# A change to a kernel

A Trainium2 kernel in Tile. Each change is traced through the code before it is run; then its result is given, and at the end why.

## The inputs

From the reference program:

~~~python
D_MODEL = 1024
BATCH = 1
SEQ = 128
DEPTH = 1
DEC_BATCH = 1
DEC_SEQ = 1024
PAST_LEN = 128
GRID_W = 64
GLA_HEADS = 4
GLA_DK = D_MODEL // 16
GLA_DV = D_MODEL // 8
GLA_LOWRANK = 16
GLA_GATE_NORM = 16.0
HGRN_HEADS = 4
HGRN_EXPAND = D_MODEL // 8
HGRN_DV = D_MODEL // 8
GLA_KW = GLA_HEADS * GLA_DK
GLA_VW = GLA_HEADS * GLA_DV
HGRN_KW = HGRN_HEADS * HGRN_EXPAND
HGRN_VW = HGRN_HEADS * HGRN_DV
IN_SIZES = (GLA_KW, GLA_KW, GLA_VW, GLA_VW, 2 * GLA_LOWRANK, HGRN_KW, 2 * HGRN_KW, HGRN_VW, HGRN_VW)
IN_WIDTH = GLA_KW * 2 + GLA_VW * 2 + 2 * GLA_LOWRANK + HGRN_KW * 3 + HGRN_VW * 2
FFN_HIDDEN = ((8 * D_MODEL // 3 + 127) // 128) * 128
CONV_W = 3
CHUNK = 16
EPS = 1e-6
kernel_name = 'hybrid_gla_hgrn2_diffusion_step'
_drawn_inputs = setup_inputs
def setup_inputs(seed: int = 0) -> dict:
    key = jax.random.key(seed)
    ks = jax.random.split(key, 24)
    n = lambda i, shape: jax.random.normal(ks[i], shape, jnp.float32)
    return {
        'x_prompt': n(0, (BATCH, SEQ, D_MODEL)),
        'x_sample': n(1, (DEC_BATCH, DEC_SEQ, D_MODEL)),
        'state_gla': 0.5 * n(2, (DEC_BATCH, DEPTH, 2, GLA_HEADS, GLA_DK, GLA_DV)),
        'state_hgrn': 0.5 * n(3, (DEC_BATCH, DEPTH, 2, HGRN_HEADS, HGRN_EXPAND, HGRN_DV)),
        'c': n(4, (DEC_BATCH, D_MODEL)),
        'c_ctx': n(5, (D_MODEL,)),
        'w_ada': 0.5 * D_MODEL ** -0.5 * n(6, (DEPTH, D_MODEL, 6 * D_MODEL)),
        'b_ada': 0.02 * n(7, (DEPTH, 6 * D_MODEL)),
        'norm1': 1.0 + 0.02 * n(8, (DEPTH, D_MODEL)),
        'norm2': 1.0 + 0.02 * n(9, (DEPTH, D_MODEL)),
        'w_in': D_MODEL ** -0.5 * n(10, (DEPTH, D_MODEL, IN_WIDTH)),
        'w_gla_up': GLA_LOWRANK ** -0.5 * n(11, (DEPTH, 2, GLA_LOWRANK, GLA_KW)),
        'b_gla': 0.1 * n(12, (DEPTH, 2, GLA_KW)),
        'hgrn_lb': 0.5 * n(13, (DEPTH + 1, 2, HGRN_KW)),
        'gla_norm': 1.0 + 0.02 * n(14, (DEPTH, GLA_DV)),
        'hgrn_norm': 1.0 + 0.02 * n(15, (DEPTH, HGRN_DV)),
        'w_out': D_MODEL ** -0.5 * n(16, (DEPTH, D_MODEL, D_MODEL)),
        'w_ffn_up': D_MODEL ** -0.5 * n(17, (DEPTH, D_MODEL, 2 * FFN_HIDDEN)),
        'ffn_conv': (CONV_W * CONV_W) ** -0.5 * n(18, (DEPTH, CONV_W, CONV_W, 2 * FFN_HIDDEN)),
        'b_ffn_conv': 0.02 * n(19, (DEPTH, 2 * FFN_HIDDEN)),
        'w_ffn_down': FFN_HIDDEN ** -0.5 * n(20, (DEPTH, FFN_HIDDEN, D_MODEL)),
        'final_norm': 1.0 + 0.02 * n(21, (D_MODEL,)),
    }
def setup_inputs(seed=0):
    import zlib
    import numpy as np
    out = dict(_drawn_inputs(seed))
    spreads = {}
    factors = {'state_gla': 8.0,
     'state_hgrn': 7.513,
     'norm2': 8.0,
     'gla_norm': 8.0,
     'hgrn_norm': 8.0,
     'b_ffn_conv': 8.0,
     'final_norm': 2.749}
    for name, (base, spread) in spreads.items():
        noise = np.random.default_rng([zlib.crc32(name.encode()), seed]).standard_normal(out[name].shape)
        drawn = base * np.exp(spread * noise) if base else spread * noise
        out[name] = __import__('jax').numpy.asarray(drawn.astype(out[name].dtype))
    for name, factor in factors.items():
        out[name] = (out[name] * factor).astype(out[name].dtype)
    return out
~~~

## The kernel

This version passes the check below. Parts that the changes do not touch are left out, as marked.

~~~python
from contextlib import ExitStack, nullcontext
from itertools import chain
import concourse.bass as bass
import concourse.tile as tile
from concourse import mybir
from concourse._compat import with_exitstack
F32 = mybir.dt.float32
F32R = mybir.dt.float32r
BF16 = mybir.dt.bfloat16
U8 = mybir.dt.uint8
AF = mybir.ActivationFunctionType
ALU = mybir.AluOpType
PSUM = bass.MemoryType.PSUM
DRAM = bass.MemoryType.DRAM
P = 128
D = 1024
NS = 1024
NT = 1152
NTILE = 9
KT = 8
BL = 384
# ... lines 22 to 27 left out
LB = 32
NROW = 16
# ... lines 30 to 40 left out
def kernel_body(ctx: ExitStack, tc: tile.TileContext, ins, outs, stop=None):
    nc = tc.nc
    y_prompt, y_sample, new_gla, new_hgrn = outs
    def pool(stack, name, bufs, space=None, side=None):
# ... lines 45 to 47 left out
        return stack.enter_context(tc.tile_pool(name=name, bufs=bufs, reuse_waits="tile", **kw))
    mm = nc.tensor.matmul
    anchor = {}
    def after(key):
        return tc.issue_after(anchor[key].ins) if key in anchor else nullcontext()
    def split_lo(eng, out, full, hi):
        return eng.tensor_tensor(out, full, hi.bitcast(F32), op=ALU.subtract)
    const = pool(ctx, "const", 1)
    es_w = ExitStack()
    mixc = pool(es_w, "mixc", 1)
# ... lines 58 to 62 left out
    ident = const.tile([P, P], F32, name="ident")
    mhalf = const.tile([P, 1], F32, name="mhalf")
    nc.gpsimd.memset(mhalf, -0.5)
    one_c = const.tile([P, 1], F32, name="one_c")
# ... lines 67 to 71 left out
    scr_lr = [dram.tile([P, BL], F32, name=f"scr_lr{b}") for b in range(3)]
# ... lines 73 to 86 left out
    def load_w(srcs, shape, eng):
        if slots["fixed"]:
            raw = next_raw()
            hi, lo = slots["fixed"].pop(0)
            slots["fixed"].append((hi, lo))
        else:
            wp = turn("w")
            raw = turn("raw").tile([P] + shape, F32, name="raw", tag="raw")
            hi = wp["h"].tile([P] + shape, F32R, name="wh", tag="wh")
            lo = wp["l"].tile([P] + shape, F32R, name="wl", tag="wl")
# ... lines 97 to 102 left out
        def split():
            nc.scalar.activation(hi, raw, AF.Copy)
            split_lo(eng, lo, raw, hi)
        if slots["hold"]:
            slots["held"].append(split)
        else:
            split()
        return hi, lo
    def split_w_out(f):
        for i, t in enumerate(load_w(w_out[f * P : (f + 1) * P, :], [D], nc.gpsimd)):
            nc.gpsimd.dma_start(scr_wo[f][:, i, :], t.bitcast(F32))
    def reload_w_out(f):
        slots["n"] += 1
        wp = turn("w")
        hi = wp["h"].tile([P, D], F32R, name="wh", tag="wh")
        lo = wp["l"].tile([P, D], F32R, name="wl", tag="wl")
        for i, t in enumerate((hi, lo)):
            nc.sync.dma_start(t.bitcast(F32), scr_wo[f][:, i, :])
        return hi, lo
    def w_cols(wap, c, eng):
        return load_w(wap[:, c : c + P].rearrange("(k p) c -> p k c", p=P), [KT, P], eng)
# ... lines 124 to 139 left out
    w_ada = ins["w_ada"][0]
    seq = []
    def seq_cols(c):
        seq.append((1, lambda: w_cols(w_in, c, nc.gpsimd)))
    def seq_wide(c):
        seq.append((2, lambda: w_wide(w_in, [c], nc.gpsimd)))
    stored = set()
    def seq_w_out(*fs):
        for f in fs:
            stored.add(len(seq))
            seq.append((1, lambda f=f: split_w_out(f)))
# ... lines 151 to 177 left out
    seq.append((1, held_cols))
    n_in = len(seq)
    for f in (0, 1, 2, 7):
        seq.append((1, lambda f=f: reload_w_out(f)))
    seq.append((1, lambda: reload_w_out(0)))
# ... lines 183 to 198 left out
    def seq_product(p):
        for j in range(NPAIR):
            seq.append((1, lambda j=j: load_pair(p, j)))
    for p in (1, 2, 6):
        seq_product(p)
    seq.append((0, lambda: split_prompt()))
    for f in range(NHID):
        seq.append((1, lambda f=f: w_rows(w_down, f, nc.vector)))
    for p in (7, 5, 4, 3):
        seq_product(p)
    pos = {"used": 0, "issued": 0, "got": [], "end": n_in + 3, "slots": 3}
    def prefetch_w(limit=99):
        slots = 0
        k = pos["used"]
        while k < pos["end"] and slots + seq[k][0] <= min(limit, pos["slots"]):
            slots += seq[k][0]
            if k >= pos["issued"]:
                pos["got"].append(seq[k][1]())
                pos["issued"] = k + 1
            k += 1
    def next_w():
        prefetch_w()
        while pos["used"] in stored:
            pos["used"] += 1
            prefetch_w()
        pos["used"] += 1
        return pos["got"][pos["used"] - 1]
    def next_ws(n):
        prefetch_w()
        pos["used"] += n
        return pos["got"][pos["used"] - n : pos["used"]]
    es_ps1 = ExitStack()
    ps_mm = pool(es_ps1, "ps_mm", 2, PSUM)
    ps_lv = pool(es_ps1, "ps_lv", 2, PSUM)
    ps_x = pool(es_ps1, "ps_x", 1, PSUM)
    ps_o = pool(es_ps1, "ps_o", 2, PSUM)
    ps_a = pool(es_ps1, "ps_a", 1, PSUM)
# ... lines 236 to 240 left out
    rowp = pool(es0, "rows", 1)
    wap_ = pool(es0, "wa", 12)
    xp = pool(es0, "x", 3)
    tp = pool(es0, "t", 7)
    crow = rowp.tile([16, P], F32, name="crow")
    nc.sync.dma_start(crow[0:8, :], ins["c_ctx"].rearrange("(k p) -> k p", p=P))
    nc.sync.dma_start(crow[8:16, :], ins["c"].rearrange("o (k p) -> (o k) p", p=P))
    nc.sync.dma_start(ident, ins["ident"])
    modr = {}
    def load_bias(gi, g):
        nc.vector.memset(modr[g], 0.0)
        t = modr[g][:, :]
        pitch = list(t.ap[0])[0]
        for v in range(2):
            dst = bass.AP(t.tensor, t.offset + v * pitch, [[32 * pitch, 4], [1, 512]])
            nc.scalar.dma_start(dst, ins["b_ada"][0, gi * 2048 : (gi + 1) * 2048].rearrange("(j n) -> j n", j=4))
    csil = rowp.tile([16, P], F32, name="csil")
    nc.scalar.activation(csil, crow, AF.Sigmoid)
    nc.vector.tensor_tensor(csil, csil, crow, op=ALU.mult)
    cT = mixc.tile([P, KT, 32], F32, name="cT")
    nc.vector.memset(cT, 0.0)
# ... lines 262 to 280 stand in the diff
            nc.tensor.transpose(pt[:, q, :], modr[g][:, q * P : (q + 1) * P], ident)
        for jj, j in enumerate(js):
            nc.vector.tensor_copy(dst[:, 4 * jj : 4 * jj + 4, :], pt[:, :, 32 * j : 32 * j + 2])
    vrow = rowp.tile([P, P], F32, name="vrow")
    nc.vector.memset(vrow, 0.0)
    r = 0
    col = {}
    for nm, ap, n in (
        ("norm1", ins["norm1"].rearrange("o (k p) -> (o k) p", p=P), 8),
        ("norm2", ins["norm2"].rearrange("o (k p) -> (o k) p", p=P), 8),
        ("b_gla", ins["b_gla"].rearrange("o d (k p) -> (o d k) p", p=P), 4),
        ("lb", ins["hgrn_lb"].rearrange("l d (k p) -> (l d k) p", p=P), 16),
# ... lines 293 to 298 stand in the diff
        r += n
    vcol = const.tile([P, P], F32, name="vcol")
    x_in = {}
    def load_x(t):
        x_in[t] = (xp if t > 5 else wap_).tile([P, D], F32, name="xt", tag="xt" if t > 5 else "wa")
        nc.sync.dma_start(x_in[t], x_src(t))
    def rstd_of(sq_pool, x, tag, junk=None):
        if junk is None:
            junk = sq_pool.tile([P, D], BF16, name="junk", tag="junk" + tag, bufs=1)
        st = sq_pool.tile([P, 2], F32, name="st", tag="st" + tag, bufs=4)
        nc.scalar.activation(junk, x, AF.Square, accum_out=st[:, 0:1])
        nc.vector.tensor_scalar(st[:, 0:1], st[:, 0:1], 1.0 / D, EPS, op0=ALU.mult, op1=ALU.add)
        anchor["pow"] = nc.gpsimd.tensor_tensor(st[:, 1:2], st[:, 0:1], mhalf[:, 0:1], op=ALU.pow)
        return st
# ... lines 313 to 380 stand in the diff
    nc.vector.tensor_tensor(lbt[:, 0, :], l0, l1, op=ALU.max)
    nc.vector.tensor_tensor(lbt[:, 1, :], l0, lbt[:, 0, :], op=ALU.subtract)
    nc.vector.tensor_tensor(lbt[:, 2, :], l1, lbt[:, 0, :], op=ALU.subtract)
    nc.scalar.activation(lbt[:, 1:3, :], lbt[:, 1:3, :], AF.Exp)
    nc.vector.tensor_tensor(lbt[:, 3, :], lbt[:, 1, :], lbt[:, 2, :], op=ALU.add)
    nc.vector.reciprocal(lbt[:, 3, :], lbt[:, 3, :])
    lb_c = mixc.tile([P, 8], F32, name="lb_c")
    om_c = mixc.tile([P, 8], F32, name="om_c")
    nc.vector.tensor_tensor(lb_c, lbt[:, 1, :], lbt[:, 3, :], op=ALU.mult)
    nc.vector.tensor_tensor(om_c, lbt[:, 2, :], lbt[:, 3, :], op=ALU.mult)
    def modulate(g, xns, s, b, hi, lo, psum, tpool, lo_eng, each=None, t_act=(), kts=range(KT)):
        for kt in kts:
            pool_, tag = psum[kt % len(psum)]
            pt = pool_.tile([P, BL], F32, name="x", tag=tag)
            for i in range(3):
                nc.tensor.transpose(pt[:, i * P : (i + 1) * P], xns[i][:, kt * P : (kt + 1) * P], ident)
            t = tpool.tile([P, BL], F32, name="tt", tag="tt")
            parts = [(0, BL, 1)] if g < 2 else [(0, 2 * P, 1), (2 * P, BL, 0)]
            for c0, c1, v in parts:
                if kt in t_act:
                    nc.scalar.activation(
                        t[:, c0:c1], pt[:, c0:c1], AF.Identity, scale=s(kt, v), bias=b(kt, v)
                    )
                    continue
                nc.vector.tensor_scalar(
                    t[:, c0:c1], pt[:, c0:c1], s(kt, v), b(kt, v), op0=ALU.mult, op1=ALU.add
                )
            h_, l_ = hi(kt, g), lo(kt, g)
            for (c0, c1, hp_), (_, _, lp_) in zip(h_, l_):
                nc.scalar.activation(hp_, t[:, c0:c1], AF.Copy)
                split_lo(lo_eng[kt % len(lo_eng)], lp_, t[:, c0:c1], hp_)
            if each is not None:
# ... lines 413 to 427 stand in the diff
        t = new_pj(nm)
# ... lines 429 to 489 stand in the diff
    for j in range(0, P, LB):
        nc.vector.tensor_copy(low_masks[j : j + LB], mraw[j : j + LB, 0:NLOW, j : j + LB])
    es0.close()
    s2 = const.tile([P, KT, 2], F32, name="s2")
    b2 = const.tile([P, KT, 2], F32, name="b2")
    gate1, conv_c, last_head, w_late, again = {}, [], [], {}, {}
    vp = pool(es1, "v", 4)
    fbp = pool(es1, "fb", 2)
    kp = pool(es1, "k", 2)
# ... lines 499 to 508 left out
    def proj_d_steps(w, b, done):
        hi, lo = w
        ps = ps_mm.tile([P, BL], F32, name="mm", tag="mm")
        n = 0
        for kt in range(KT):
            for a, h in ((hi, h1h), (hi, h1l), (lo, h1h)):
                anchor["fill"] = mm(ps, a[:, kt, :], h[kt][b], start=(n == 0), stop=(n == 23))
                n += 1
            if kt == KT - 1:
                done(ps)
            yield 3 * BL
    def proj_t_steps(w, t, done):
        ps = ps_mm.tile([P, 2 * P], F32, name="mm", tag="mm")
        ts_ = slice(t % 3 * P, (t % 3 + 1) * P)
        n = 0
        for kt in range(KT):
            hi, lo = w[kt // 4]
            for h, a in ((h1h, hi), (h1h, lo), (h1l, hi)):
                anchor["fill"] = mm(
                    ps, h[kt][t // 3][:, ts_], a[:, kt % 4, :], start=(n == 0), stop=(n == 23)
                )
                n += 1
            if kt == KT - 1:
                done(ps)
            yield 3 * 2 * P
    def cols_steps(into, nm, scale=1.0):
        w = next_w()
        for b in ORDER:
            def done(ps, b=b):
                into[b] = evac(ps, nm, scale)
            yield from proj_d_steps(w, b, done)
    def v_steps(into):
        w = next_w()
        vs = [vp.tile([P, NTILE, P], F32, name="v", tag="v") for _ in range(2)]
        into.extend(vs)
        for t in T_ORDER:
            def done(ps, t=t):
                for i in range(2):
                    nc.scalar.activation(vs[i][:, t, :], ps[:, i * P : (i + 1) * P], AF.Copy)
            yield from proj_t_steps(w, t, done)
    def g_steps(into, norm_col):
        w = next_w()
        for b in range(3):
            def done(ps, b=b):
                g = new_pj("g")
                with after("exp"):
                    anchor["sigmoid"] = nc.scalar.activation(g, ps, AF.Sigmoid)
                nc.vector.scalar_tensor_tensor(
                    g, ps, vcol[:, norm_col : norm_col + 1], g, op0=ALU.mult, op1=ALU.mult
                )
                into[b] = g
            yield from proj_d_steps(w, b, done)
    D_COLS, V_COLS = 9 * KT * BL, 3 * NTILE * KT * 2 * P
# ... lines 562 to 564 left out
    for n in range(6):
# ... lines 566 to 573 left out
        groups.append(u)
    groups[0].q, groups[0].k = first_q, first_k
# ... lines 576 to 578 left out
    def fill_steps():
        early = []
        for f in range(2):
            early.append(qp.tile([P, 2, BL], F32R, name="me", tag="Q"))
# ... lines 583 to 586 left out
        conv_c.append(late.tile([P, 396], F32, name="convc"))
# ... lines 588 to 593 left out
        for g in "BC":
            modr[g] = rawp.tile([P, 512], F32, name="modr", tag="raw")
            nc.sync.dma_start(modr[g], scr_mod[g])
# ... lines 597 to 606 left out
        assert pos["issued"] == pos["used"] + 2
        ws = dict(enumerate(pos["got"][pos["used"] : pos["used"] + 2]))
        pos["used"] += 2
        ms = [None, load_merged(0, 1), load_merged(0, 2)]
        wos = {f: wop.tile([P, 2, D], F32R, name="wo", tag=f"wo{f}") for f in (3, 5, 6, 4)}
        for f in (3, 5, 6):
            held = nc.sync.dma_start(wos[f].bitcast(F32), scr_wo[f])
        with tc.issue_after(held.ins):
            ws[2] = next_w()
        nc.sync.dma_start(wos[4].bitcast(F32), scr_wo[4])
        ms.append(load_merged(0, 3))
# ... lines 618 to 620 left out
        for v in range(2):
            nc.vector.scalar_tensor_tensor(
                s2[:, :, v], s2[:, :, v], one_c[:, 0:1], vcol[:, col["norm2"] : col["norm2"] + 8], op0=ALU.add, op1=ALU.mult
# ... lines 624 to 628 left out
        for b in range(2):
            if b == 1:
                ms = [load_merged(b, p) for p in range(4)]
            for i in range(3):
# ... lines 633 to 637 left out
                for half, f in FIRST if t == 0 else [(half, f) for half in range(2) for f in range(7)]:
                    cs = slice(half * 512, (half + 1) * 512)
                    if f == 0:
                        pss[half] = ps_mm.tile([P, 512], F32, name="mm", tag="mm")
                    ps = pss[half]
                    for n, (a, wi) in enumerate(((0, 0), (0, 1), (1, 0))):
                        lhs = early[f][:, a, ts_] if b == 0 and f < 2 else ms[f // 2][:, f % 2, a, ts_]
                        anchor["fill"] = mm(ps, lhs, ws[f][wi][:, cs], start=(f + n == 0), stop=(f == 6 and n == 2))
                    if f == 6:
                        e = evp.tile([P, 512], F32, name="ev", tag="ev")
                        nc.vector.tensor_tensor(e, ps, gate[:, cs], op=ALU.mult)
# ... lines 649 to 657 left out
                if t == 2:
                    for j in range(4):
                        pt = ps_x.tile([P, 512], F32, name="x", tag="x")
                        nc.tensor.transpose(pt[:, 0:99], cr[0:99, j * P : (j + 1) * P], ident[0:99, 0:99])
                        nc.vector.tensor_copy(conv_c[0][:, 99 * j : 99 * j + 99], pt[:, 0:99])
                if t == 4:
                    pos["end"] = n_in + 4
                    w_late.update({f: ws[f] for f in range(1, 7)})
                    w_late[7] = next_w()
# ... lines 667 to 670 left out
    def part_cols(into, nm, scale=1.0):
        parts.append((cols_steps, (into, nm, scale), D_COLS))
    def part_v(into):
        parts.append((v_steps, (into,), V_COLS))
    def part_g(n):
        u = groups[n]
        for i in range(len(u.heads)):
            parts.append((g_steps, (u.g[i], col["gla_norm" if u.gla else "hgrn_norm"]), D_COLS))
    part_cols(groups[1].q, "qj", 0.125)
    part_cols(groups[1].k, "kj")
    part_v(groups[1].v)
    for n in range(2, 6):
        part_g(n - 2)
        m = groups[n]
        for into, nm in ((m.f, "fj"), (m.bb, "bj"), (m.q, "qj")):
            part_cols(into, nm)
# ... lines 687 to 691 left out
    parts.append((fill_steps, (), FILL_COLS))
# ... lines 693 to 696 left out
    wupp = pool(es1, "wup", 1)
    def start_group(u):
        if u.gla:
            u.wup = wupp.tile([P, 2, P], F32, name="wup4", tag="wup")
            nc.sync.dma_start(u.wup, ins["w_gla_up_pad"][u.tau])
            src = [
                ins["state_gla"][0, 0, d, 2 * u.tau : 2 * u.tau + 2].rearrange("h k v -> (h k) v") for d in range(2)
            ]
            u.new = lambda d: new_gla[0, 0, d, 2 * u.tau : 2 * u.tau + 2].rearrange("h k v -> (h k) v")
        else:
            src = [ins["state_hgrn"][0, 0, d, u.hd] for d in range(2)]
            u.new = lambda d: new_hgrn[0, 0, d, u.hd]
        for d, st, c in ((0, u.stf, 0), (1, u.stb, 7)):
            st[c] = stp.tile([P, P], F32, name="st", tag="st")
            nc.sync.dma_start(st[c], src[d])
    def gates(u, b):
        fb = fbp.tile([P, 2, BL], F32, name="fb", tag="fb")
# ... lines 714 to 724 stand in the diff
                bcs.append(bc)
            with tc.issue_after(first.ins), after("sigmoid"):
                ld = nc.scalar.preload_act_table_set("natural_log_exp_and_others")
            with tc.issue_after(ld.ins):
                for d in range(2):
                    a = k[:, d, :]
                    f = fb[:, 1 - d, :]
                    nc.scalar.activation(a, a, AF.Exp, scale=-1.0)
                    nc.scalar.activation(a, a, AF.Ln, bias=one_c[:, 0:1])
                    nc.vector.tensor_scalar(f, pss[d], bcs[d], 0.0, op0=ALU.add, op1=ALU.min)
                    nc.vector.tensor_tensor(f, f, a, op=ALU.subtract)
                    anchor["exp"] = nc.scalar.activation(f, f, AF.Exp, scale=1.0 / 16.0)
            nc.scalar.activation(k[:, 0, :], u.k[b], AF.Copy)
            nc.vector.tensor_copy(k[:, 1, :], u.k[b])
            return fb, k, u.k[b]
        for i, src in ((1, u.f[b]), (0, u.bb[b])):
# ... lines 741 to 743 left out
            with after("exp"):
                nc.scalar.activation(fb[:, i, :], src, AF.Sigmoid)
                nc.scalar.activation(k[:, dd, :], src, AF.Sigmoid, scale=-1.0)
# ... lines 747 to 751 left out
    def levels(u, b, fb, k, k0):
        q = u.q[b]
        Q = qp.tile([P, 2, BL], F32, name="Q", tag="Q")
# ... lines 755 to 761 left out
        def mixed(src, lev):
            h, NB = halves(lev)
            t = mp.tile([P, BL], F32, name="m15", tag="m15")
            nc.scalar.activation(
                aps(t, 0, [[2 * h, NB], [h, 2], [1, h]]), aps(src, 0, [[2 * h, NB], [BL + h, 2], [1, h]]), AF.Copy
# ... lines 767 to 779 left out
        def queries(lev, src, i, j, r0, r1):
            c = i * P + j * LB
            if lev < NLOW:
                h = 1 << max(lev, 0)
                if src is not Q:
                    return src[r0:r1, c : c + LB]
                return aps(Qf_, c, [[2 * h, LB // (2 * h)], [BL + h, 2], [1, h]], r0, r1)
# ... lines 787 to 789 left out
            return (src[r0:r1, o] if src is Q else src[r0:r1])[:, c : c + w]
        def burst(*parts):
            widths = [LB << max(lev - NLOW, 0) for lev, _, _ in parts]
            pss = [ps_lv.tile([P, 3 * sum(widths)], F32, name="lv", tag="lv") for _ in u.heads]
            strips, at = [], 0
            for w in widths:
                strips.append([ps[:, at : at + 3 * w].rearrange("p (i n) -> p i n", i=3) for ps in pss])
                at += 3 * w
            last = anchor.get("paced")
            with tc.high_priority(offset=BURST_AHEAD):
                for (lev, keys, src), got in zip(parts[::-1], strips[::-1]):
                    for i in range(3):
                        for j in range(P // LB):
                            js = slice(j * LB, (j + 1) * LB)
                            for ps, (r0, r1) in zip(got, u.heads):
                                with tc.issue_after(last.ins) if last is not None else nullcontext():
                                    last = mm(
                                        ps[js, i, :],
                                        keys[r0:r1, i * P + j * LB : i * P + (j + 1) * LB],
                                        queries(lev, src, i, j, r0, r1),
                                        start=True,
                                        stop=True,
                                        skip_group_check=True,
                                    )
            return strips, last
        def keep(lev, strip):
            for S_, SL_, ps in zip(S, SL, strip):
                if lev < NLOW:
                    nc.vector.copy_predicated(SL_, low_masks[:, lev : lev + 1, :].to_broadcast([P, 3, LB]), ps)
# ... lines 819 to 821 left out
                nc.vector.copy_predicated(
                    S_.rearrange("p i (j n) -> p i j n", j=n),
                    masks[:, lev : lev + 1, :].rearrange("p o (j n) -> p o j n", j=n).to_broadcast([P, 3, n, w]),
                    ps.unsqueeze(2).to_broadcast([P, 3, n, w]),
                )
        k_0 = mixed(kf_, 0)
        (diag, s0), last = burst((-1, k0, q), (0, k_0, Q))
        for SL_, ps in zip(SL, diag):
            nc.scalar.activation(SL_, ps, AF.Copy, scale=2.0 if u.gla else 1.0)
# ... lines 831 to 833 left out
        for lev in (1, 3, 5):
# ... lines 835 to 842 left out
            if lev == 3:
                for S_, SL_ in zip(S, SL):
                    for j in range(LB, P, LB):
                        nc.scalar.activation(S_[j : j + LB, :, j : j + LB], SL_[j : j + LB], AF.Copy)
# ... lines 847 to 852 left out
    def state_steps(u, b, k):
        tl = u.tot[b]
        for i in (2, 1, 0):
# ... lines 856 to 858 left out
            pku = ps_x.tile([P, 4, P], F32, name="x", tag="x")
            pk, pu = pku[:, 0:2, :], pku[:, 2:4, :]
            for d in need:
                nc.tensor.transpose(pk[:, d, :], k[:, d, i * P : (i + 1) * P], ident)
            kts = ktp.tile([P, 2, P], F32, name="kt", tag="kt")
            d0, d1 = need[0], need[-1] + 1
            nc.scalar.activation(kts[:, d0:d1, :], pk[:, d0:d1, :], AF.Copy)
            yield "product", 0
            for d in need:
                for v, (r0, r1) in zip(u.v, u.heads):
                    anchor["mm"] = mm(pu[r0:r1, d, :], kts[:, d, r0:r1], v[:, c, :], start=True, stop=True, skip_group_check=True)
            if c == 8:
                for d in range(2):
                    o = stp.tile([P, P], F32, name="st", tag="st")
                    nc.scalar.activation(o, pu[:, d, :], AF.Copy)
                    nc.gpsimd.dma_start(u.new(d), o)
            else:
                if 0 in need:
                    u.stf[c + 1] = stp.tile([P, P], F32, name="st", tag="st")
                    nc.scalar.activation(u.stf[c + 1], pu[:, 0, :], AF.Copy)
# ... lines 879 to 893 left out
    def out_first(u, i, b):
        r0, r1 = u.heads[i]
        S, Q = u.res[b][0][i], u.res[b][1]
# ... lines 897 to 916 left out
    def out_inter(u, b):
        Q = u.res[b][1]
        pos_ = [ps_o.tile([P, 3, P], F32, name="o", tag="o") for _ in u.heads]
        for j in range(2 if b == 2 else 3):
            c = 3 * b + j
            for d, st in ((1, u.stf[c]), (0, u.stb[c])):
                for po, (r0, r1) in zip(pos_, u.heads):
                    anchor["mm"] = mm(
# ... lines 925 to 929 left out
                        skip_group_check=True,
# ... lines 931 to 940 left out
    def out_second(u, i, b, on):
        pt = ps_o.tile([P, BL], F32, name="o", tag="o")
# ... lines 943 to 945 left out
        nc.vector.tensor_tensor(rs, pt, u.g[i][b], op=ALU.mult)
# ... lines 947 to 950 left out
        if u is groups[2] or u is groups[4]:
            hi = flat(vp.tile([P, NTILE, P], F32R, name="hi", tag="v"))[:, 0:BL]
        else:
            hi = op_.tile([P, BL], F32R, name="hi", tag="on")
        lo = rs.bitcast(F32R)
# ... lines 956 to 958 left out
        for j, part in enumerate((hi, lo)):
# ... lines 960 to 972 left out
        before = None
# ... lines 974 to 997 left out
    def ada_load(spare=False):
        if ada_todo:
            g, kt, half = ada_todo.pop(0)
            if spare:
                piece = flat(vp.tile([P, NTILE, P], F32, name="v", tag="v"))[:, 0:1024]
                piece = piece.rearrange("p (j n) -> p j n", j=4)
            else:
                piece = rawp.tile([P, 4, 256], F32, name="raw", tag="raw")
# ... lines 1006 to 1009 left out
    def ada_product():
        if not ada_open:
            return
        g, kt, half, piece = ada_open.pop(0)
        if kt == 0 and half == 0:
            ada_ps[g] = ps_a.tile([P, 512], F32, name="ada", tag="ada")
        for j in range(4):
            mm(
# ... lines 1018 to 1022 left out
                skip_group_check=True,
            )
        if kt == KT - 1 and half == 1:
            modr[g] = rawp.tile([P, 512], F32, name="modr", tag="raw")
# ... lines 1027 to 1033 left out
    def stream(goal, after):
        nonlocal streamed
        while streamed < goal:
            with tc.issue_after(after.ins) if after is not None else nullcontext():
                got = next(steps, None)
# ... lines 1039 to 1043 left out
    for n, u in enumerate(groups):
# ... lines 1045 to 1051 left out
        for bi, b in enumerate(ORDER):
            fb, k, k0 = ready
            lv = levels(u, b, fb, k, k0)
# ... lines 1055 to 1085 left out
            drain(lv)
# ... lines 1087 to 1104 left out
        with tc.issue_after(ran[eng].ins) if eng in ran else nullcontext():
            ran[eng] = fn()
    UP0 = ("11", "12", "21", "22", "s1", "s2", "s4", "s3")
    def prepare_up():
# ... lines 1109 to 1119 left out
        def split(nm, place, keep):
            hi = fbp.tile([P, 512], F32R, name="up_hi", tag="fb")
            lo = fbp.tile([P, 512], F32R, name="up_lo", tag="fb") if keep else r[place].bitcast(F32R)
# ... lines 1123 to 1147 left out
    pos.update(end=n_out, slots=2)
# ... lines 1149 to 1155 left out
    HB = {"h": {}, "l": {}}
    h2a = pool(es_h2, "h2a", 1, side="right")
    for nm in ("b11", "b21"):
# ... lines 1159 to 1169 left out
    modr["B"] = mbq.tile([P, 704], F32, name="modrB")[:, 0:512]
# ... lines 1171 to 1175 left out
    def gate_bc(t, js, v):
        for half, j in enumerate(js):
            pt = ps_p.tile([P, 512], F32, name="x", tag="x")
# ... lines 1179 to 1190 left out
    pieces = (slice(0, 256), slice(256, 512))
# ... lines 1192 to 1199 left out
    def half_lo(nm, n, raw):
        hi, lo = HB["h"][nm][:, :, pieces[n]], HB["l"][nm][:, :, pieces[n]]
        run("dve", lambda: split_lo(nc.vector, lo, raw, hi))
    us, xts, xns, sts, mhs_, turned, gated = {}, {}, {}, {}, {}, {}, {}
    X_IN = {2: "xa", 3: "xb", 6: "xa", 7: "xb", 8: "xa"}
    X_OUT = ["n0", "n1", "n2", "n3", "n4", "n2", "n0", "n1", "n3"]
# ... lines 1206 to 1218 left out
    def new_xn(t):
        q = {"n3": xaq, "n4": x4q}.get(X_OUT[t], xnq)
        xns[t] = q.tile([P, D], F32, name="xn2", tag=X_OUT[t])
# ... lines 1222 to 1239 left out
    def turn3(g, kt):
        pt = turned[g, kt] = ps_p.tile([P, BL], F32, name="x", tag="x")
# ... lines 1242 to 1246 left out
    def modulate3(g, kt):
        k, kk, pt = kt // 4, kt % 4, turned[g, kt]
# ... lines 1249 to 1253 left out
    def turn2(k2):
        pt = turned[2, k2] = ps_p.tile([P, 2, 256], F32, name="x", tag="x")
# ... lines 1256 to 1264 left out
    def turn_prompt():
        for q in range(2):
            pt = turned["p", q] = ps_p.tile([P, 4, P], F32, name="x", tag="x")
# ... lines 1268 to 1336 left out
    for kt in range(0, KT, 2):
# ... lines 1338 to 1360 left out
    for kt in range(0, KT, 2):
# ... lines 1362 to 1390 left out
    for nm, fs in (("b22", (3, 4)), ("t2", (5, 6))):
# ... lines 1392 to 1435 left out
    wup = pool(ctx, "wup", 1)
# ... lines 1437 to 1439 left out
    W = {k: wup.tile([P, 9, 4, P], F32R, name=f"wu{k}") for k in "hl"}
# ... lines 1441 to 1448 left out
    def next_slots(now, before22):
        for x in range(4):
            r2, r1 = [now["s1"], before22], [now["s4"], now["21"]]
# ... lines 1452 to 1462 left out
    def plan_slots(plan):
        if len(plan) == NHID:
            return plan if all(b == a + 1 for a, b in last_pairs(plan)) else None
        for new in next_slots(plan[-1], free_slot(plan)):
            got = plan_slots(plan + [new])
# ... lines 1468 to 1473 left out
        if nm in ("11", "12", "21", "22"):
# ... lines 1475 to 1484 left out
    def split_parts(c, names):
# ... lines 1486 to 1491 left out
        hi, lo = (aps(flat(W[k]), ss[0] * 512, dims) for k in "hl")
# ... lines 1493 to 1495 left out
    def split_slots(c, names, eng):
        hi, lo = split_parts(c, names)
# ... lines 1498 to 1501 left out
        eng.tensor_tensor(r["s1"], r["21"], r["22"], op=ALU.add)
# ... lines 1503 to 1505 left out
    def up_product(dst, c, a, b, start, stop, kts=range(4)):
        n = 3 * kts[0]
        for kt in kts:
            for x, y in (("h", "h"), ("h", "l"), ("l", "h")):
                last = mm(
# ... lines 1511 to 1515 left out
                    skip_group_check=True,
# ... lines 1517 to 1525 left out
    def load_first(nm, dst=None):
# ... lines 1527 to 1529 left out
    for nm in ("11", "12"):
# ... lines 1531 to 1533 left out
    for nm in ("s1", "s2", "s4", "22", "21", "11", "s3", "12"):
# ... lines 1535 to 1548 left out
        for kt in range(KT):
# ... lines 1550 to 1569 left out
        hi, second[names] = split_parts(1, names)
# ... lines 1571 to 1610 left out
    sums = [t.rearrange("j p f -> p j f") for t in scr_t]
# ... lines 1612 to 1668 left out
    def up(c, p, kts=range(4)):
# ... lines 1670 to 1725 left out
        last = nc.gpsimd.tensor_tensor(accg, accg, accu, op=ALU.mult)
# ... lines 1727 to 1857 left out
    pos.update(end=len(seq), slots=6)
# ... lines 1859 to 1910 left out
        y, q, last = ys[t], sq[t], 1 - first
# ... lines 1912 to 1924 left out
        for js in ([tuple(range(head))] if head else []) + [(j,) for j in range(head, NPAIR - tail)] + ([tuple(range(NPAIR - tail, NPAIR))] if tail else []):
# ... lines 1926 to 1969 left out
    product(yb, True, True, with_copy(0, 0, yb, p1, ALU.add), beside=beside)
# ... lines 1971 to 1974 left out
        hi, lo = next_w()
# ... lines 1976 to 2037 left out
    ins = {
        n: nc.dram_tensor(f"in_{n}_dram", s, dt, kind="ExternalInput").ap() for n, (s, dt) in shapes.items()
    }
# ... lines 2041 to 2056 left out
~~~

## The check

Each version is built for the chip and then run in the instruction-level simulator with its race detector on. The run must end, and the outputs must be finite and agree with the reference within bounds. A version can fail by a data race, a semaphore race, a deadlock, NaN or inf, wrong values, a read of memory that it has not written, or a refusal by the build. The simulator fills memory that was never written with NaN and refuses most reads of bytes that still belong to an earlier tile. Tile gives a tile its slot at its first write; tiles of one tag take their slots in the order in which the code first writes them, while other ready work may be reordered; a deadlock over slots is found when the kernel is built. The race detector takes semaphore waits and drains, with what follows from them, as order. Queue order serves between TensorE's matmuls and transposes, except in the row-tile case below; on another engine it does not order a compute instruction's write after an earlier compute instruction's read, whatever the distance. It also counts as data races, when nothing orders them, two engines on one PSUM bank and 32-partition quadrant, reads included; two matmuls from different row tiles of one tiling mode into one bank and quadrant; and two Pool instructions in which different Q7 cores both read or both write the same 16 partitions, the cores being counted from each operand's start partition. A wait on an engine's compute instruction covers its earlier compute instructions. Most reads of SBUF or PSUM bytes last written under another tensor's name are refused, padding included.

## Change 1, to the kernel above

~~~diff
--- before.py
+++ after.py
@@ -262,19 +262,10 @@
     pt = ps_x.tile([P, 512], F32, name="x", tag="x")
     nc.tensor.transpose(pt[:, 0:16], csil, ident[0:16, 0:16])
     nc.vector.tensor_copy(cT[:, :, 0:2], pt[:, 0:16].rearrange("p (v k) -> p k v", v=2))
-    def ada_mm(ps, piece, kt, js):
-        for i, j in enumerate(js):
-            mm(
-                ps[32 * j : 32 * j + 32, :],
-                cT[:, kt, :],
-                piece[:, i * 512 : (i + 1) * 512],
-                start=(kt == 0),
-                stop=(kt == KT - 1),
-                skip_group_check=True,
-            )
-    modc = {}
-    def ada_finish(g, ps):
-        nc.vector.tensor_tensor(modr[g], ps, modr[g], op=ALU.add)
+    pairs_of = rowp.tile([P, 2], F32, name="pairs_of")
+    nc.vector.tensor_tensor(pairs_of, ident[:, 0:2], ident[:, 32:34], op=ALU.add)
+    for j in (2, 3):
+        nc.vector.tensor_tensor(pairs_of, pairs_of, ident[:, 32 * j : 32 * j + 2], op=ALU.add)
     def ada_cols(g, js, dst):
         pt = ps_x.tile([P, 4, P], F32, name="x", tag="x")
         for q in range(4):
@@ -293,6 +284,7 @@
         ("gla_norm", ins["gla_norm"], 1),
         ("hgrn_norm", ins["hgrn_norm"], 1),
         ("conv_b", ins["b_ffn_conv"].rearrange("o (k p) -> (o k) p", p=P), 44),
+        ("b_ada", ins["b_ada"][:, 0:2048].rearrange("o (k p) -> (o k) p", p=P), 16),
     ):
         nc.scalar.dma_start(vrow[r : r + n, :], ap)
         col[nm] = r
@@ -313,68 +305,67 @@
     def norm_x(t):
         st = rstd_of(tp, x_in[t], "p")
         nc.vector.tensor_scalar(x_in[t], x_in[t], st[:, 1:2], None, op0=ALU.mult)
-    modA = [rowp.tile([2 * 32, 512], F32, name=f"modA{i}") for i in range(2)]
-    for i in range(2):
-        nc.vector.memset(modA[i], 0.0)
-        t = modA[i][:, :]
-        pitch = list(t.ap[0])[0]
-        for v in range(2):
-            dst = bass.AP(t.tensor, t.offset + v * pitch, [[32 * pitch, 2], [1, 512]])
-            nc.scalar.dma_start(
-                dst, ins["b_ada"][0, 0:2048].rearrange("(j h n) -> h j n", j=2, h=2)[i]
-            )
-    psA = []
-    for i in range(2):
-        ps = (ps_a, ps_mm)[i].tile([2 * 32, 512], F32, name="ada", tag=("ada", "mm")[i])
-        psA.append(ps)
-        for kt in range(KT):
-            wa = wap_.tile([P, 2, 512], F32, name="wa", tag="wa")
-            nc.sync.dma_start(
-                wa, w_ada[kt * P : (kt + 1) * P, 0:2048].rearrange("p (j h n) -> p h j n", j=2, h=2)[:, i]
-            )
-            for j in range(2):
-                mm(
-                    ps[32 * j : 32 * j + 32, :],
-                    cT[:, kt, :],
-                    wa[:, j, :],
-                    start=(kt == 0),
-                    stop=(kt == KT - 1),
-                    skip_group_check=True,
+    def load_quarter(q):
+        pieces = []
+        for c in range(0, KT, 2):
+            wa = wap_.tile([P, 2, 2, 256], F32, name="wa", tag="wa")
+            for a in range(2):
+                r = (c + a) * P
+                nc.sync.dma_start(
+                    wa[:, a],
+                    w_ada[r : r + P, 0:2048].rearrange("p (s n) -> p s n", s=2)[:, :, q * 256 : (q + 1) * 256],
                 )
-            if i == 0 and kt == 3:
-                for t in (6, 7, 8):
-                    load_x(t)
-        if i == 0:
-            for t in (6, 7, 8):
-                norm_x(t)
+            pieces.append(wa)
+        return pieces
     wlr = rowp.tile([P, KT, 32], F32, name="wlr")
+    for t in (6, 7, 8):
+        load_x(t)
+    prefetch_w(1)
     nc.sync.dma_start(wlr, w_in[:, 1536:1568].rearrange("(k p) c -> p k c", p=P))
-    prefetch_w(1)
-    for t in (3, 4, 5, 0, 1, 2):
+    quarters = [load_quarter(0)]
+    prefetch_w(2)
+    quarters.append(load_quarter(1))
+    for t in (3, 4, 5):
         load_x(t)
-        if t == 5:
-            prefetch_w(2)
     pt = ps_x.tile([P, 512], F32, name="x", tag="x")
     nc.tensor.transpose(pt[:, 0:P], vrow, ident)
     nc.vector.tensor_copy(vcol, pt[:, 0:P])
-    s1 = [mixc.tile([P, 4, 2], F32, name=f"s1_{i}") for i in range(2)]
-    b1 = [mixc.tile([P, 4, 2], F32, name=f"b1_{i}") for i in range(2)]
-    def ada_first(i):
-        nc.vector.tensor_tensor(modA[i], psA[i], modA[i], op=ALU.add)
-        pt = ps_x.tile([P, 4, P], F32, name="x", tag="x")
-        for q in range(4):
-            nc.tensor.transpose(pt[:, q, 0:64], modA[i][:, q * P : (q + 1) * P], ident[0:64, 0:64])
-        nc.vector.tensor_copy(b1[i], pt[:, :, 0:2])
-        for v in range(2):
-            nc.vector.scalar_tensor_tensor(
-                s1[i][:, :, v],
-                pt[:, :, 32 + v],
-                one_c[:, 0:1],
-                vcol[:, col["norm1"] + 4 * i : col["norm1"] + 4 * i + 4],
+    scale1 = rowp.tile([P, KT], F32, name="scale1")
+    nc.vector.tensor_scalar(scale1, vcol[:, col["b_ada"] + 8 : col["b_ada"] + 16], 1.0, None, op0=ALU.add)
+    for t in (6, 7, 8):
+        norm_x(t)
+    s1 = [rowp.tile([P, 2, 2], F32, name=f"s1_{i}") for i in range(4)]
+    b1 = [rowp.tile([P, 2, 2], F32, name=f"b1_{i}") for i in range(4)]
+    def ada_quarter(q):
+        ps = ps_x.tile([P, 512], F32, name="x", tag="x")
+        for kt in range(KT):
+            j = kt % 4
+            mm(
+                ps[32 * j : 32 * j + 32, :],
+                cT[:, kt, :],
+                quarters[q][kt // 2][:, kt % 2].rearrange("p s n -> p (s n)"),
+                start=(kt < 4),
+                stop=(kt >= 4),
+                skip_group_check=True,
+            )
+        sums = rowp.tile([P, 512], F32, name="sums", tag="sums", bufs=2)
+        nc.scalar.activation(sums, ps, AF.Copy)
+        pm = ps_o.tile([P, 512], F32, name="o", tag="o")
+        for i in range(4):
+            mm(pm[:, 2 * i : 2 * i + 2], sums[:, i * P : (i + 1) * P], pairs_of, start=True, stop=True, skip_group_check=True)
+        for h in range(2):
+            kt = 2 * q + h
+            nc.vector.tensor_scalar(
+                b1[q][:, h, :], pm[:, 2 * h : 2 * h + 2], vcol[:, col["b_ada"] + kt : col["b_ada"] + kt + 1], None, op0=ALU.add
+            )
+            nc.vector.tensor_scalar(
+                s1[q][:, h, :],
+                pm[:, 4 + 2 * h : 6 + 2 * h],
+                scale1[:, kt : kt + 1],
+                vcol[:, col["norm1"] + kt : col["norm1"] + kt + 1],
                 op0=ALU.add,
                 op1=ALU.mult,
             )
-    ada_first(0)
     lbt = mixc.tile([P, 4, 8], F32, name="lbt")
     l0 = vcol[:, col["lb"] : col["lb"] + 8]
     l1 = vcol[:, col["lb"] + 8 : col["lb"] + 16]
@@ -413,15 +404,11 @@
                 each(kt, t)
     h1h = [[hp.tile([P, BL], F32R, name=f"h1h{k}", tag="h") for _ in range(3)] for k in range(KT)]
     h1l = [[hp.tile([P, BL], F32R, name=f"h1l{k}", tag="h") for _ in range(3)] for k in range(KT)]
-    def proj_d(w, b):
+    def proj_part(ps, w, b, kts):
         hi, lo = w
-        ps = ps_mm.tile([P, BL], F32, name="mm", tag="mm")
-        n = 0
-        for kt in range(KT):
-            for a, h in ((hi, h1h), (hi, h1l), (lo, h1h)):
-                mm(ps, a[:, kt, :], h[kt][b], start=(n == 0), stop=(n == 23))
-                n += 1
-        return ps
+        for kt in kts:
+            for n, (a, h) in enumerate(((hi, h1h), (hi, h1l), (lo, h1h))):
+                mm(ps, a[:, kt, :], h[kt][b], start=(kt + n == 0), stop=(kt == KT - 1 and n == 2))
     def new_pj(nm):
         return pjp.tile([P, BL], F32, name=nm, tag="pj")
     def evac(ps, nm, scale=1.0):
@@ -429,61 +416,86 @@
         nc.scalar.activation(t, ps, AF.Copy, scale=scale)
         return t
     first_q, first_k = {}, {}
-    for g in (2, 1, 0):
-        if g < 2:
-            for t in range(3 * g, 3 * g + 3):
+    wq = next_w()
+    wk = pos["got"][1]
+    sums_of = {
+        (2, 0): ps_mm.tile([P, BL], F32, name="mm", tag="mm"),
+        (2, 1): ps_mm.tile([P, BL], F32, name="mm", tag="mm"),
+        (1, 0): ps_a.tile([P, 512], F32, name="ada", tag="ada")[:, 0:BL],
+        (1, 1): ps_lv.tile([P, BL], F32, name="lv", tag="lv"),
+    }
+    plr = ps_lv.tile([P, BL], F32, name="lv", tag="lv")
+    def turn_x(g, kts, each):
+        modulate(
+            g,
+            [x_in[t] for t in range(3 * g, 3 * g + 3)],
+            lambda k, v: s1[k // 2][:, k % 2, v : v + 1],
+            lambda k, v: b1[k // 2][:, k % 2, v : v + 1],
+            lambda k, g: [(0, BL, h1h[k][g])],
+            lambda k, g: [(0, BL, h1l[k][g])],
+            ((ps_o, "o"),),
+            tp,
+            (nc.gpsimd, nc.vector),
+            each,
+            (1, 3, 5, 7) if g else (2, 5),
+            kts,
+        )
+    def lr_products(held, rows, width):
+        last = None
+        while held:
+            kt, t = held.pop()
+            r = rows + 32 * (kt % width)
+            with tc.issue_after(last.ins) if last is not None else nullcontext():
+                last = mm(
+                    plr[r : r + 32, :], wlr[:, kt, :], t, start=(kt < width), stop=(kt >= KT - width), skip_group_check=True
+                )
+    def part(g, q):
+        held = []
+        turn_x(g, (2 * q, 2 * q + 1), lambda kt, t: held.append((kt, t)))
+        lr_products(held, 64 * (2 - g), 2)
+        for n, w in enumerate((wq, wk)):
+            proj_part(sums_of[g, n], w, g, (2 * q, 2 * q + 1))
+    ada_quarter(0)
+    part(2, 0)
+    quarters.append(load_quarter(2))
+    ada_quarter(1)
+    part(2, 1)
+    for t in (3, 4, 5):
+        norm_x(t)
+    quarters.append(load_quarter(3))
+    part(1, 0)
+    part(1, 1)
+    for t in (0, 1, 2):
+        load_x(t)
+    next_w()
+    ada_quarter(2)
+    part(2, 2)
+    part(1, 2)
+    ada_quarter(3)
+    part(2, 3)
+    for g in (2, 1):
+        if g == 1:
+            part(1, 3)
+            for t in (0, 1, 2):
                 norm_x(t)
-        xns = [x_in[t] for t in range(3 * g, 3 * g + 3)]
-        plr = ps_mm.tile([P, BL], F32, name="mm", tag="mm")
-        parts_lr = []
-        def lr_part(kt, t):
-            parts_lr.append((kt, t))
-            if len(parts_lr) < 4:
-                return
-            last = None
-            while parts_lr:
-                kt, t = parts_lr.pop()
-                j = kt % 4
-                with tc.issue_after(last.ins) if last is not None else nullcontext():
-                    last = mm(
-                        plr[32 * j : 32 * j + 32, :],
-                        wlr[:, kt, :],
-                        t,
-                        start=(kt < 4),
-                        stop=(kt >= 4),
-                        skip_group_check=True,
-                    )
-        for i in range(2):
-            if g == 2 and i == 1:
-                ada_first(1)
-            modulate(
-                g,
-                xns,
-                lambda k, v: s1[k // 4][:, k % 4, v : v + 1],
-                lambda k, v: b1[k // 4][:, k % 4, v : v + 1],
-                lambda k, g: [(0, BL, h1h[k][g])],
-                lambda k, g: [(0, BL, h1l[k][g])],
-                ((ps_o, "o"), (ps_lv, "lv")),
-                tp,
-                (nc.vector,) if g == 2 and i == 0 else (nc.gpsimd, nc.vector),
-                lr_part,
-                (1, 3, 5) if g == 2 else (2, 5),
-                range(4 * i, 4 * i + 4),
-            )
-        lrs = tp.tile([P, BL], F32, name="lrs", tag="lrs", bufs=1)
-        nc.scalar.activation(lrs, plr, AF.Copy)
-        nc.scalar.dma_start(scr_lr[g], lrs)
-        if g == 2:
-            wq = next_w()
-            first_q[2] = evac(proj_d(wq, 2), "qj", 0.125)
-            wk = next_w()
-        elif g == 1:
-            first_k[2] = evac(proj_d(wk, 2), "kj")
-            first_q[1] = evac(proj_d(wq, 1), "qj", 0.125)
-        else:
-            first_k[1] = evac(proj_d(wk, 1), "kj")
-            first_q[0] = evac(proj_d(wq, 0), "qj", 0.125)
-            first_k[0] = evac(proj_d(wk, 0), "kj")
+        first_q[g] = evac(sums_of[g, 0], "qj", 0.125)
+        first_k[g] = evac(sums_of[g, 1], "kj")
+    lrs = tp.tile([P, BL], F32, name="lrs", tag="lrs", bufs=1)
+    nc.scalar.activation(lrs, plr, AF.Copy)
+    for g, r in ((2, 0), (1, 64)):
+        nc.scalar.dma_start(scr_lr[g][r : r + 64], lrs[r : r + 64])
+    plr = ps_lv.tile([P, BL], F32, name="lv", tag="lv")
+    for i in range(2):
+        held = []
+        turn_x(0, range(4 * i, 4 * i + 4), lambda kt, t: held.append((kt, t)))
+        lr_products(held, 0, 4)
+    lrs = tp.tile([P, BL], F32, name="lrs", tag="lrs", bufs=1)
+    nc.scalar.activation(lrs, plr, AF.Copy)
+    nc.scalar.dma_start(scr_lr[0], lrs)
+    for into, w, nm, scale in ((first_q, wq, "qj", 0.125), (first_k, wk, "kj", 1.0)):
+        ps = ps_mm.tile([P, BL], F32, name="mm", tag="mm")
+        proj_part(ps, w, 0, range(KT))
+        into[0] = evac(ps, nm, scale)
     mraw = wap_.tile([P, 7, P], F32, name="mraw", tag="wa")
     nc.sync.dma_start(mraw, ins["masks"])
     nc.vector.tensor_copy(masks, mraw)
@@ -714,11 +726,12 @@
         k = kp.tile([P, 2, BL], F32, name="k", tag="k")
         if u.gla:
             lrs = op_.tile([P, BL], F32, name="lr", tag="on")
-            nc.sync.dma_start(lrs, scr_lr[b])
+            r0, r1 = ((0, P), (64, P), (0, 64))[b]
+            nc.sync.dma_start(lrs[r0:r1], scr_lr[b][r0:r1])
             pss, bcs = [], []
             for d in range(2):
                 ps = ps_o.tile([P, BL], F32, name="o", tag="o")
-                mm(ps, u.wup[:, d, :], lrs, start=True, stop=True)
+                mm(ps, u.wup[r0:r1, d, :], lrs[r0:r1], start=True, stop=True)
                 bc = vcol[:, col["b_gla"] + 2 * d + u.tau : col["b_gla"] + 2 * d + u.tau + 1]
                 first = nc.scalar.activation(k[:, d, :], ps, AF.Abs, bias=bc)
                 pss.append(ps)
~~~

### Trace

**Step 1. Hunks in order.**
- Hunk 1 removes `ada_mm`, `modc` and `ada_finish`; it adds `pairs_of` [P,2] in `rowp`, built on DVE from `ident`.
- Hunk 2 adds 16 rows of `b_ada` to `vrow`.
- Hunk 3 replaces the `modA`/`psA` halves by four `load_quarter`/`ada_quarter` pieces (tag "wa" in `wap_`, `ps_x`, `ps_o`, `sums`), moves `s1`/`b1` to `rowp` as four tiles each, and reorders `load_x`, `prefetch_w` and `norm_x`.
- Hunk 4 turns `proj_d` into `proj_part` on a given PSUM tile.
- Hunk 5 interleaves groups 2 and 1 by quarter, with four long-lived sums in `ps_mm`, `ps_a` and `ps_lv`, and one shared `plr`.
- Hunk 6 makes `gates` load and contract only `r0:r1` of the low-rank rows.

**Step 2. `pairs_of`.** Its columns are `ident[:, 0:2] + ident[:, 32:34]`, then 64:66 and 96:98. Entry [p,v] is 1 exactly for p = 32j+v, j = 0..3. `ident` arrives by DMA under that name before these reads. Every operand starts at partition 0, so the two DVE inputs share a quadrant.

**Step 3. The bias rows.** Do they fit? 8+8+4+16+1+1+44 = 82, and 16 more give 98 of 128. `vrow` is zeroed, loaded, transposed through `ps_x` and copied to `vcol` before `scale1` reads `vcol`. Rows 0..7 are shift and 8..15 scale, which agrees with the old j=0 feeding `b1` and j=1 feeding `s1`.

**Step 4. `load_quarter`.** For q=0, c=0, a=0: the source is rows 0:128, `(s n)` with n=1024, sliced to [P,2,256]; the destination `wa[:, 0]` is [P,2,256]. For q=3, c=6, a=1: rows 896:1024, columns 768:1024 of each half. All 4 KiB of each piece are written, and kt is read at `[kt // 2][:, kt % 2]`. Sound.

**Step 5. `ada_quarter` by hand.** kt=0 writes `ps[0:32]` with start; kt=3 writes 96:128 with start; kt=4 adds to 0:32 and stops; kt=7 finishes 96:128. Each quadrant holds one group. The Trainium skill's PSUM page says `first_mm` clears the bits of the bank over the quadrants written, so the four starts do not clear each other. K is 128 throughout, hence column tiles only, no differing row tiles. `cT` was zeroed, so M=32 writes real zeros and `sums` copies 128 written partitions.

Then `pm[:, 2*i:2*i+2]` = `sums` block transposed times `pairs_of`: output [128,2]. The four starts in one bank clear bits, but nothing accumulates later, so data stays. i=0,1 are shift for kt 2q and 2q+1; i=2,3 scale. The DVE reads `pm[:, 2h:2h+2]` and `pm[:, 4+2h:6+2h]` match. One PSUM input, and two fp32 pointer scalars: legal. The value (scale + 1 + bias) * norm1 equals the old one.

**Step 6. Slots of "wa", 12.** Do the loads lock up? Quarters 0 and 1 take 8, x3..x5 make 11. Quarter 2 needs three releases, after `ada_quarter(0)`. Quarter 3 brings the count to 19, seven releases: quarter 0 and three of quarter 1, both consumed earlier. x0 takes the eighth. x1 and x2 need pieces of quarter 2 (or x3, x4), whose consumers come later in the code. Those consumers need only quarter 2 and quarter 3, already ahead on the sync queue, and `wq`/`wk`. Nothing they need sits behind x1, so the wait ends.

**Step 7. PSUM slots.** `ps_mm` (2) holds the group 2 sums, `ps_a` (1) group 1's q, `ps_lv` (2) `plr` and group 1's k. `ps_x` serves `ada_quarter`, `ps_o` serves `pm` and `modulate`. The second `plr` waits for the copy to `lrs` or the evacuation of (1,1); the last `ps_mm` tiles wait for group 2's evacuation. No cycle. In "tt" (7) at most two, later four, tiles are held before `lr_products` frees them.

**Step 8. Accumulation.** `proj_part` starts at kt+n==0 and stops at kt=7, n=2; quarters run 0..3 for each group, each in its own bank. `lr_products` for g=2 uses rows 0 and 32, for g=1 rows 64 and 96: start for kt 0 and 1, stop for 6 and 7. Popping kt 2q+1 first is harmless, as odd and even kt sit in different quadrants. The copy `lrs` follows `part(1, 3)`, so all 128 rows are written.

**Step 9. s1/b1 order.** part(2,0) follows ada_quarter(0); part(2,1) and part(1,1) follow (1); part(2,2), part(1,2) follow (2); part(2,3), part(1,3) follow (3). x3..x5 are normalised before part(1,0), x0..x2 before group 0. Every tile is written before its read.

**Step 10. Weights.** `wk = pos["got"][1]` needs two issued entries: `prefetch_w(2)` did that. The second `next_w()` may fetch into `wq`'s slot while `wq` is still to be read. Tile holds that first write until the release, and `wq`'s remaining matmuls depend on nothing from the new weights. The number of `next_w` calls stays two, so the later `issued == used + 2` count is unchanged. What `seq[2]` is lies in omitted lines.

**Step 11. `gates`.** b=2 reads rows 0:64, b=1 rows 64:128, b=0 all; writers were `scr_lr[2][0:64]`, `scr_lr[1][64:128]`, and the whole of `scr_lr[0]`. Only loaded bytes of `lrs` are read. The old four strips all needed the same 32 weight rows, so two strips with two repeats give the full sum. Could the K=64 row tiles collide in a `ps_o` bank with another row tile? The slot passes on only after ACT's Abs and DVE's add have read it; those waited for the matmul, and the next writer waits for them. Semaphore order, not queue order. d=0 and d=1 use separate banks.

**Step 12. Space and removed names.** `sums` (2×2 KiB) replaces `modA` (2×2 KiB); the rest is a few hundred bytes. No printed line still names `ada_mm`, `modc`, `ada_finish`, `proj_d` or `modA`; the omitted lines cannot be judged.

**Step 13. Weighing.** No fault was found in the printed lines. The riskiest new access is the half-height contraction in `gates`; `scr_lr[g][r : r + 64]` with matching `r0, r1` closes it. The forecast is that the version will pass, with the remaining doubt on omitted users of removed helpers.

Verdict before the run: it passes the check (chance of passing: 82 in 100).

### Result

The version passed the check.

## Why change 1 passed

A near version was refused by the build:

~~~text
ValueError: Not enough space for pool "wup" with 1 kb per partition, max_allocated=0 in MemoryType.SB. There was 0.9375 kb per partition left
  Pool allocated at kernel.py:48
  line 2067, in kernel: build(nc, {n: (a.shape, mybir.dt.from_np(a.dtype)) for n, a in arrays.items()})
  line 2058, in build: kernel_body(tc, ins, outs, stop)
~~~

From that version to this one:

~~~diff
--- before.py
+++ after.py
@@ -335,6 +335,6 @@
     for t in (6, 7, 8):
         norm_x(t)
-    s1 = [mixc.tile([P, 2, 2], F32, name=f"s1_{i}") for i in range(4)]
-    b1 = [mixc.tile([P, 2, 2], F32, name=f"b1_{i}") for i in range(4)]
+    s1 = [rowp.tile([P, 2, 2], F32, name=f"s1_{i}") for i in range(4)]
+    b1 = [rowp.tile([P, 2, 2], F32, name=f"b1_{i}") for i in range(4)]
     def ada_quarter(q):
         ps = ps_x.tile([P, 512], F32, name="x", tag="x")
~~~

The easiest place to break was space in the long-lived pool. The near version kept `s1` and `b1` in `mixc`, and its message says pool "wup" needed 1 kb where 0.9375 kb was left: 1024 against 960 bytes, 64 short. That pool is `wupp`, whose single tile `[P, 2, P]` in F32 is 1024 bytes; the later "wup" holding `W` needs 36 KiB for `W` alone.

The lines that differ explain it. A tile is padded to 32 bytes per partition. The earlier kernel had four 32-byte tiles in `mixc`, 128 bytes. Eight `[P, 2, 2]` tiles hold 16 bytes each but take 32, so 256 bytes: 128 more, enough to turn a fit into a refusal.

With `rowp.tile([P, 2, 2], F32, name=f"s1_{i}")` the tiles belong to `es0`. Their last reader is `turn_x(0, ...)`, before `es0.close()`, and `wupp` is opened after it. By this arithmetic 960 + 256 = 1216 bytes remain (not run as a figure). The limit comes from the message, the padding from Tile's stated rule, the lifetime from the code.

The new partial reads hold too: `lrs[r0:r1]` is loaded before the matching matmul, and all four quadrants of `plr` are written before the shared copy.

On a chip. No chip run of this version is shown, and a pass in the simulator leaves that open.

The trace in hindsight. The data-flow steps carried the forecast: 5 on the start flags, 6 and 7 on slots, 8 on the strips, 11 on half height. The tightest risk was not reached. Step 12 compared `sums` with `modA` inside `rowp`, but did not see that moving `s1` and `b1` out of `mixc` is what leaves room for `wupp`; step 1 had listed the move. Step 11's "all needed the same 32 weight rows" was inferred, since the contents of `w_gla_up_pad` are not printed; the pass supports it. Step 10 leaned on unprinted `seq` entries, and step 12 left omitted users of removed helpers open; the build and run settle both for the simulator.

To carry over. When a change splits small tiles into more tiles, count each at its padded size and check whether their pool is still open when later pools are allocated; temporaries read only before a stack closes fit in a pool of that stack.
